# Start-up loads cut into smaller pieces, and the low-half weight split shared between GpSimd and VectorE for selected chunks

A Trainium2 kernel in raw Bass, reviewed for correctness before it was run.

## The reference

~~~python
import math
import jax, jax.numpy as jnp
from jax import lax
import numpy as np
D_MODEL = 1024
BATCH = 1
SEQ = 512
DEPTH = 1
DEC_BATCH = 1
DEC_SEQ = 256
PAST_LEN = 128
HEAD_DIM = 64
N_HEADS_A = 8
N_HEADS_B = 8
N_KV_B = 2
WIDTH_A = N_HEADS_A * HEAD_DIM
WIDTH_B = N_HEADS_B * HEAD_DIM
KV_WIDTH_B = N_KV_B * HEAD_DIM
MIX_WIDTH = WIDTH_A + WIDTH_B
DILATED_PATTERNS = ((128, 1), (512, 4), (2048, 16))
GRID_W = 64
ROPE_THETA = 10000.0
Q_BLOCK = 128
LN_EPS = 1e-5
RMS_EPS = 1e-6
NEG_BIG = -1e30
DEEPNORM_ALPHA = (2.0 * DEPTH) ** 0.25
DEEPNORM_BETA = (8.0 * DEPTH) ** -0.25
IN_SIZES = (WIDTH_A, WIDTH_A, WIDTH_A, WIDTH_A, WIDTH_B, KV_WIDTH_B, KV_WIDTH_B, WIDTH_B)
IN_WIDTH = 4 * WIDTH_A + 2 * WIDTH_B + 2 * KV_WIDTH_B
IN_SPLITS = tuple(int(v) for v in np.cumsum(IN_SIZES)[:-1])
kernel_name = "hymba_dilated_gqa_axial_encoder"
def _rope_cos_sin(pos, dim):
    inv_freq = 1.0 / (ROPE_THETA ** (jnp.arange(0, dim, 2, dtype=jnp.float32) / dim))
    ang = pos.astype(jnp.float32)[:, None] * inv_freq[None, :]
    ang = jnp.concatenate([ang, ang], axis=-1)
    return jnp.cos(ang), jnp.sin(ang)
def _rope(x, cos, sin):
    xf = x.astype(jnp.float32)
    x1, x2 = jnp.split(xf, 2, axis=-1)
    rot = jnp.concatenate([-x2, x1], axis=-1)
    return (xf * cos[None, :, None, :] + rot * sin[None, :, None, :]).astype(x.dtype)
def _axial_rope(x, row, col):
    half = x.shape[-1] // 2
    cr, sr = _rope_cos_sin(row, half)
    cc, sc = _rope_cos_sin(col, half)
    return jnp.concatenate([_rope(x[..., :half], cr, sr), _rope(x[..., half:], cc, sc)], axis=-1)
def _rms_norm_heads(x, g):
    xf = x.astype(jnp.float32)
    xf = xf * lax.rsqrt(jnp.mean(xf * xf, axis=-1, keepdims=True) + RMS_EPS)
    return (xf * g.astype(jnp.float32)).astype(x.dtype)
def _dilated_attention(q, k, v):
    b, n, h, dh = q.shape
    scale = dh ** -0.5
    nb = n // Q_BLOCK
    qb = q.reshape(b, nb, Q_BLOCK, h, dh).transpose(1, 0, 2, 3, 4)
    starts = jnp.arange(nb, dtype=jnp.int32) * Q_BLOCK
    def block(args):
        q_blk, start = args
        qpos = start + jnp.arange(Q_BLOCK, dtype=jnp.int32)
        lses, outs = [], []
        for window, dil in DILATED_PATTERNS:
            half = window // (2 * dil)
            offs = dil * jnp.arange(-half, half + 1, dtype=jnp.int32)
            kpos = qpos[:, None] + offs[None, :]
            valid = (kpos >= 0) & (kpos < n)
            kidx = jnp.clip(kpos, 0, n - 1)
            kg = k[:, kidx]
            vg = v[:, kidx]
            s = jnp.einsum('bqhd,bqlhd->bhql', q_blk, kg,
                           preferred_element_type=jnp.float32) * scale
            s = jnp.where(valid[None, None], s, NEG_BIG)
            m = jnp.max(s, axis=-1, keepdims=True)
            p = jnp.exp(s - m)
            den = jnp.sum(p, axis=-1, keepdims=True)
            o = jnp.einsum('bhql,bqlhd->bqhd', p, vg.astype(jnp.float32))
            o = o / jnp.transpose(den, (0, 2, 1, 3))
            lse = jnp.transpose((m + jnp.log(den))[..., 0], (0, 2, 1))
            lses.append(lse)
            outs.append(o)
        w = jax.nn.softmax(jnp.stack(lses, axis=0), axis=0)
        out = jnp.sum(w[..., None] * jnp.stack(outs, axis=0), axis=0)
        return out.astype(q.dtype)
    out = lax.map(block, (qb, starts))
    return out.transpose(1, 0, 2, 3, 4).reshape(b, n, h, dh)
def _gqa_attention(q, k, v):
    b, n, hq, dh = q.shape
    hkv = k.shape[2]
    g = hq // hkv
    scale = dh ** -0.5
    nb = n // Q_BLOCK
    qb = q.reshape(b, nb, Q_BLOCK, hkv, g, dh).transpose(1, 0, 2, 3, 4, 5)
    def block(q_blk):
        s = jnp.einsum('bqkgd,bskd->bkgqs', q_blk, k,
                       preferred_element_type=jnp.float32) * scale
        p = jax.nn.softmax(s, axis=-1)
        o = jnp.einsum('bkgqs,bskd->bqkgd', p, v.astype(jnp.float32))
        return o.astype(q.dtype)
    out = lax.map(block, qb)
    return out.transpose(1, 0, 2, 3, 4, 5).reshape(b, n, hq, dh)
def _layer_norm(x, g, b):
    xf = x.astype(jnp.float32)
    mu = jnp.mean(xf, axis=-1, keepdims=True)
    var = jnp.mean(jnp.square(xf - mu), axis=-1, keepdims=True)
    y = (xf - mu) * lax.rsqrt(var + LN_EPS) * g.astype(jnp.float32) + b.astype(jnp.float32)
    return y.astype(x.dtype)
def _layer(x, w_in, w_out, q_norm, k_norm, ln_g, ln_b):
    b, n, _ = x.shape
    rows = n // GRID_W
    pos = jnp.arange(n, dtype=jnp.int32)
    row = jnp.repeat(jnp.arange(rows, dtype=jnp.int32), GRID_W)
    col = jnp.tile(jnp.arange(GRID_W, dtype=jnp.int32), rows)
    h = jnp.einsum('bnd,de->bne', x, w_in)
    qa, ka, va, ga, qb, kb, vb, gb = jnp.split(h, IN_SPLITS, axis=-1)
    cos, sin = _rope_cos_sin(pos, HEAD_DIM)
    qa = _rope(qa.reshape(b, n, N_HEADS_A, HEAD_DIM), cos, sin)
    ka = _rope(ka.reshape(b, n, N_HEADS_A, HEAD_DIM), cos, sin)
    va = va.reshape(b, n, N_HEADS_A, HEAD_DIM)
    out_a = _dilated_attention(qa, ka, va).reshape(b, n, WIDTH_A) * jax.nn.silu(ga)
    qb = _axial_rope(_rms_norm_heads(qb.reshape(b, n, N_HEADS_B, HEAD_DIM), q_norm), row, col)
    kb = _axial_rope(_rms_norm_heads(kb.reshape(b, n, N_KV_B, HEAD_DIM), k_norm), row, col)
    vb = vb.reshape(b, n, N_KV_B, HEAD_DIM)
    out_b = _gqa_attention(qb, kb, vb).reshape(b, n, WIDTH_B) * jax.nn.silu(gb)
    f = jnp.einsum('bne,ed->bnd', jnp.concatenate([out_a, out_b], axis=-1), w_out)
    return _layer_norm(DEEPNORM_ALPHA * x + f, ln_g, ln_b)
def setup_inputs(seed: int = 0) -> dict:
    key = jax.random.key(seed)
    ks = jax.random.split(key, 8)
    x_prompt = jax.random.normal(ks[0], (BATCH, SEQ, D_MODEL), jnp.float32)
    x_sample = jax.random.normal(ks[1], (DEC_BATCH, DEC_SEQ, D_MODEL), jnp.float32)
    col_scale = np.concatenate([
        np.ones(WIDTH_A), np.ones(WIDTH_A), np.full(WIDTH_A, DEEPNORM_BETA), np.ones(WIDTH_A),
        np.ones(WIDTH_B), np.ones(KV_WIDTH_B), np.full(KV_WIDTH_B, DEEPNORM_BETA), np.ones(WIDTH_B),
    ]).astype(np.float32)
    w_in = jax.random.normal(ks[2], (DEPTH, D_MODEL, IN_WIDTH), jnp.float32) * (D_MODEL ** -0.5)
    w_in = w_in * jnp.asarray(col_scale)[None, None, :]
    w_out = jax.random.normal(ks[3], (DEPTH, MIX_WIDTH, D_MODEL), jnp.float32) * (MIX_WIDTH ** -0.5) * DEEPNORM_BETA
    q_norm = 1.0 + 0.02 * jax.random.normal(ks[4], (DEPTH, HEAD_DIM), jnp.float32)
    k_norm = 1.0 + 0.02 * jax.random.normal(ks[5], (DEPTH, HEAD_DIM), jnp.float32)
    ln_g = 1.0 + 0.02 * jax.random.normal(ks[6], (DEPTH, D_MODEL), jnp.float32)
    ln_b = 0.02 * jax.random.normal(ks[7], (DEPTH, D_MODEL), jnp.float32)
    return {"x_prompt": x_prompt, "x_sample": x_sample, "w_in": w_in, "w_out": w_out,
            "q_norm": q_norm, "k_norm": k_norm, "ln_g": ln_g, "ln_b": ln_b}
def reference(x_prompt, x_sample, w_in, w_out, q_norm, k_norm, ln_g, ln_b):
    y_prompt = x_prompt
    y_sample = x_sample
    for i in range(DEPTH):
        y_prompt = _layer(y_prompt, w_in[i], w_out[i], q_norm[i], k_norm[i], ln_g[i], ln_b[i])
        y_sample = _layer(y_sample, w_in[i], w_out[i], q_norm[i], k_norm[i], ln_g[i], ln_b[i])
    return (y_prompt, y_sample)
_drawn_inputs = setup_inputs
def setup_inputs(seed=0):
    import zlib
    import numpy as np
    out = dict(_drawn_inputs(seed))
    spreads = {}
    factors = {'q_norm': 27.684, 'k_norm': 22.899, 'ln_g': 7.48, 'ln_b': 7.843}
    for name, (base, spread) in spreads.items():
        noise = np.random.default_rng([zlib.crc32(name.encode()), seed]).standard_normal(out[name].shape)
        drawn = base * np.exp(spread * noise) if base else spread * noise
        out[name] = __import__('jax').numpy.asarray(drawn.astype(out[name].dtype))
    for name, factor in factors.items():
        out[name] = (out[name] * factor).astype(out[name].dtype)
    return out
~~~

## The kernel before

This version passed the check below.

Parts that the change does not touch are left out, as marked.

~~~python
import math
from contextlib import ExitStack
import numpy as np
import concourse.bass as bass
from concourse import mybir
F32 = mybir.dt.float32
F32R = mybir.dt.float32r
ALU = mybir.AluOpType
ACT = mybir.ActivationFunctionType
AX = mybir.AxisListType
P = 128
D_MODEL = 1024
SEQ, DEC_SEQ = 512, 256
HEAD_DIM = 64
N_HEADS_A, N_HEADS_B, N_KV_B = 8, 8, 2
WIDTH_A, WIDTH_B, KV_WIDTH = N_HEADS_A * HEAD_DIM, N_HEADS_B * HEAD_DIM, N_KV_B * HEAD_DIM
DILATED_PATTERNS = ((128, 1), (512, 4), (2048, 16))
GRID_W = 64
ROPE_THETA = 10000.0
LN_EPS, RMS_EPS = 1e-5, 1e-6
ALPHA = 2.0 ** 0.25
SCALE = HEAD_DIM ** -0.5
NEG_BIG = -1e30
QT = SEQ // P
ST = DEC_SEQ // P
TILES = QT + ST
TOK = TILES * P
KT = D_MODEL // P
CW = 256
HPC = CW // HEAD_DIM
IN_WIDTH = 4 * WIDTH_A + 2 * WIDTH_B + 2 * KV_WIDTH
IN_CHUNKS, OUT_CHUNKS = IN_WIDTH // CW, D_MODEL // CW
COL = dict(qa=0, ka=WIDTH_A, va=2 * WIDTH_A, qb=3 * WIDTH_A, kb=3 * WIDTH_A + WIDTH_B,
           vb=3 * WIDTH_A + WIDTH_B + KV_WIDTH)
H_WIDTH = COL["vb"] + KV_WIDTH
CHUNKS = IN_CHUNKS + OUT_CHUNKS
ORDER = [10, 8, 11, 9, 12, 0, 2, 4, 6, 1, 3, 5, 7]
KEYS_B = 10
ALONE = 3
NORM, ROPE, VALUE, GATE = range(4)
KIND = {8: NORM, 9: NORM, 10: NORM, 11: GATE, 12: GATE, 0: ROPE, 1: ROPE, 2: ROPE, 3: ROPE,
        4: VALUE, 5: VALUE, 6: GATE, 7: GATE}
HOME = {10: COL["kb"], 8: COL["qb"], 9: COL["qb"] + CW, 11: 4, 12: 6, 0: 0, 1: CW, 2: 2 * CW, 3: 3 * CW,
        4: 4 * CW, 5: 5 * CW, 6: 0, 7: 2}
SLICES = KT // 2
RAW = 2
RING = 6
HEADS = N_HEADS_B + N_HEADS_A
UNITS = QT + 1
NU = HEADS * UNITS
GROUPS = QT // 2 + 1
PRING = 4
LAG = 3
STEPS = NU + LAG + 1
SPLIT_STEPS = (73, 75, 77, 79, 80, 81, 82)
OUT_IN_DRAIN = 4
BESIDE = ((0, 3), (5, 9), (55, 44), (62, 50), (65, 52), (72, 54))
MASK_W = (QT - 1) * P + SEQ
C_IDENT, C_MASK = 0, P
C_COSA = C_MASK + MASK_W
C_SINA = C_COSA + QT * HEAD_DIM
C_COSB = C_SINA + QT * HEAD_DIM
C_SINB = C_COSB + QT * HEAD_DIM
C_W = C_SINB + QT * HEAD_DIM
def shape_constants():
    c = np.zeros((P, C_W), np.float32)
    c[:, C_IDENT:C_IDENT + P] = np.eye(P, dtype=np.float32)
    dist = np.arange(P)[:, None] - np.arange(MASK_W)[None, :] + (QT - 1) * P
    count = sum(((dist % dil == 0) & (abs(dist) <= dil * (window // (2 * dil)))).astype(np.int64)
                for window, dil in DILATED_PATTERNS)
    c[:, C_MASK:C_MASK + MASK_W] = np.where(count > 0, np.log(np.maximum(count, 1)) / SCALE, NEG_BIG)
# ... lines 72 to 93 left out
def build(nc, x_prompt, x_sample, w_in, w_out, q_norm, k_norm, ln_g, ln_b, consts, y_prompt, y_sample):
    ctx = ExitStack()
    with ctx:
        def sb(name, shape, dt=F32):
            return ctx.enter_context(nc.sbuf_tensor(name, shape, dt))
        def sem(name):
            return ctx.enter_context(nc.semaphore(name))
        t_hi = sb("t_hi", [P, KT, TOK], F32R)
        t_lo = sb("t_lo", [P, KT, TOK], F32R)
        w_hi = sb("w_hi", [P, RING, 2, CW], F32R)
        w_lo = sb("w_lo", [P, RING, 2, CW], F32R)
        q_st = sb("q_st", [P, 2, TOK], F32R)
        k_hi = sb("k_hi", [P, 2, TOK], F32R)
# ... lines 107 to 112 left out
        mix_t = sb("mix_t", [P, KT, TOK])
        raw = sb("raw", [P, RAW, 2, CW])
        cst = sb("cst", [P, C_W])
        cos_k = sb("cos_k", [P, QT, HEAD_DIM])
        sin_k = sb("sin_k", [P, QT, HEAD_DIM])
# ... lines 118 to 130 left out
        scr = sb("scr", [P, TILES * HPC])
        ident = cst[:, C_IDENT:C_IDENT + P]
        cos_b = cst[:, C_COSB:C_COSB + QT * HEAD_DIM].rearrange("p (t d) -> p t d", d=HEAD_DIM)
        sin_b = cst[:, C_SINB:C_SINB + QT * HEAD_DIM].rearrange("p (t d) -> p t d", d=HEAD_DIM)
        stats = cst[:, C_COSB:C_COSB + TILES * OUT_CHUNKS * 6] \
            .rearrange("p (t c s) -> p t c s", c=OUT_CHUNKS, s=6)
        mv = cst[:, C_SINB:C_SINB + TILES * 2].rearrange("p (t s) -> p t s", s=2)
        lnr = cst[:, C_SINB + TILES * 2:C_SINB + TILES * 6].rearrange("p (t s) -> p t s", s=4)
        def table(at, t):
            k = t if t < QT else t - QT
            return cst[:, at + k * HEAD_DIM:at + (k + 1) * HEAD_DIM]
        bank = [ctx.enter_context(nc.psum_tensor(f"bank{i}", [P, 512], F32)) for i in range(8)]
        acc, s_ps, pt_ps, o_ps, t_ps = bank[0:2], bank[2:4], bank[4:6], bank[6], bank[7]
        x_loaded = [sem(f"x_loaded{t}") for t in range(TILES)]
        consts_loaded = sem("consts_loaded")
        norms_loaded = sem("norms_loaded")
        raw_loaded = [sem(f"raw_loaded{i}") for i in range(RAW)]
        hi_done = sem("w_hi_done")
        lo_done = sem("w_lo_done")
        tables_ready = sem("tables_ready")
        pool_consts = sem("pool_consts")
        xt_written, xt_hi, xt_lo = sem("xt_written"), sem("xt_hi"), sem("xt_lo")
        acc_ready = sem("acc_ready")
        act_evacuated, dve_evacuated = sem("act_evacuated"), sem("dve_evacuated")
        tanh_done = sem("tanh_done")
        products_ready, rope_added = sem("products_ready"), sem("rope_added")
        squared, summed, rstd_ready, normed = sem("squared"), sem("summed"), sem("rstd_ready"), sem("normed")
        pool_step, dve_step = sem("pool_step"), sem("dve_step")
        t_written, t_hi_done, t_lo_done = sem("t_written"), sem("t_hi_done"), sem("t_lo_done")
        v_split, keys_doubled = sem("v_split"), sem("keys_doubled")
        s_ready, s_masked = sem("s_ready"), sem("s_masked")
        exp_done = sem("exp_done")
        pt_ready, pt_hi_done, pt_lo_done = sem("pt_ready"), sem("pt_hi_done"), sem("pt_lo_done")
        pv_done, low_copied = sem("pv_done"), sem("low_copied")
        den_inverted, scaled, mixed = sem("den_inverted"), sem("scaled"), sem("mixed")
        mix_hi, mix_lo_pool, mix_lo_dve = sem("mix_hi"), sem("mix_lo_pool"), sem("mix_lo_dve")
        slice_used = sem("slice_used")
        xres_loaded = sem("xres_loaded")
        ln_loaded = sem("ln_loaded")
        stats_ready, ln_rstd, ln_normed, ln_scaled, y_ready = (
            sem("stats_ready"), sem("ln_rstd"), sem("ln_normed"), sem("ln_scaled"), sem("y_ready"))
        stored = sem("stored")
        block = ctx.enter_context(nc.Block())
        AHEAD = (IN_CHUNKS + 1) * SLICES + RAW
        def kind_of(c):
            return KIND[ORDER[c]] if c < IN_CHUNKS else None
        parts = [2 * (CW // P) if kind_of(c) == GATE else TILES for c in range(CHUNKS)]
        items = [(c, n) for c in range(CHUNKS) for n in range(parts[c])]
        index = {item: i for i, item in enumerate(items)}
        IN_ITEMS = index[(IN_CHUNKS, 0)]
# ... lines 181 to 205 left out
        WIDE = 4
# ... lines 207 to 210 left out
        def chunk_end(list_, w_chunk):
            c = ORDER.index(w_chunk)
            return sum(1 for item in list_ if item[0] <= c)
        def copies_through(w_chunk):
            c = ORDER.index(w_chunk)
            return evac[index[(c, parts[c] - 1)]][1]
        def heads_chunk(j, what):
            if j < N_HEADS_B:
                return {"q": 8 + j // HPC, "k": KEYS_B, "v": KEYS_B}[what]
            return {"q": 0, "k": 2, "v": 4}[what] + (j - N_HEADS_B) // HPC
        def late_tiles(c, n):
            return range(n * TILES // parts[c], (n + 1) * TILES // parts[c])
        def slices_at(c, n):
            at = {1: [0], 3: [1], 5: [2, 3]} if parts[c] == TILES else {0: [0], 2: [1], 3: [2, 3]}
            return [(c + 1) * SLICES + s for s in at.get(n, [])]
        def chunk_source(c):
            if c < IN_CHUNKS:
                w, at, order = w_in, ORDER[c] * CW, list(range(KT))
            else:
                w, at, order = w_out, (c - IN_CHUNKS) * CW, split_order
            return w[:, at:at + CW].rearrange("(k p) n -> p k n", p=P), order
        def x_rows(t):
            return x_prompt[t * P:(t + 1) * P, :] if t < QT else x_sample[(t - QT) * P:(t - QT + 1) * P, :]
        def y_rows(t):
            return y_prompt[t * P:(t + 1) * P, :] if t < QT else y_sample[(t - QT) * P:(t - QT + 1) * P, :]
        own_kv = [j == 0 or head_columns(j)[4] != head_columns(j - 1)[4] for j in range(HEADS)]
        def staging(j):
            return [("q", j)] + ([("k", j)] if own_kv[j] else []) + [("r", j)]
# ... lines 239 to 252 left out
        def groups_at(u):
            v = u - LAG - 1
            return [group_of(v)] if 0 <= v < NU and (v == NU - 1 or group_of(v + 1) != group_of(v)) else []
        def mixed_through(j):
            return GROUPS * (j + 1)
        def transposed_at(u):
            return group_of(u) % 2, u % UNITS % 2
        def norm_heads(c):
            return N_KV_B if ORDER[c] == KEYS_B else HPC
        @block.sync
        def _(sp):
            def load_slice(g):
                if g >= RAW:
                    sp.wait_ge(lo_done, g - RAW + 1)
                c, s = divmod(g, SLICES)
                source, order = chunk_source(c)
                k = order[2 * s]
                sp.dma_start(raw[:, g % RAW, :, :], source[:, k:k + 2, :]) \
                    .then_inc(raw_loaded[g % RAW], 16)
            for t in range(TILES):
                sp.dma_start(h[:, t, 0:D_MODEL], x_rows(t)).then_inc(x_loaded[t], 16)
                if t < RAW:
                    load_slice(t)
            for g in range(RAW, AHEAD):
                load_slice(g)
            sp.wait_ge(t_written, staged[HEADS - 1])
            sp.wait_ge(v_split, HEADS // 2 + N_KV_B)
            for t in range(TILES):
                sp.dma_start(h[:, t, 0:D_MODEL], x_rows(t)).then_inc(xres_loaded, 16)
            for n, src in enumerate((ln_g, ln_b)):
                for k in range(2):
                    sp.dma_start(h[:, 2 * n + k, 2 * WIDTH_A:3 * WIDTH_A],
                                 src[None, k * 512:(k + 1) * 512].to_broadcast([P, 512])).then_inc(ln_loaded, 16)
            for g in range(AHEAD, CHUNKS * SLICES):
                load_slice(g)
            for t in range(TILES):
                for n in range(2):
                    sp.wait_ge(y_ready, 2 * t + n + 1)
                    cols = slice(n * 512, (n + 1) * 512)
                    sp.dma_start(y_rows(t)[:, cols], h[:, t, cols]).then_inc(stored, 16)
            sp.wait_ge(stored, 2 * 16 * TILES)
        @block.tensor
        def _(pe):
            def transpose_batch(dst, pieces):
                for n, src in enumerate(pieces):
                    ins = nc.tensor.transpose(dst[0:src.shape[-1], n * P:(n + 1) * P], src, ident)
                return ins
            def x_transposes(t):
                pe.wait_ge(x_loaded[t], 16)
                for b in range(2):
                    i = 2 * t + b
                    if i >= 2:
                        pe.wait_ge(xt_lo, i - 1)
                    transpose_batch(pt_ps[i % 2], [h[:, t, (4 * b + n) * P:(4 * b + n + 1) * P] for n in range(4)]) \
                        .then_inc(xt_written, 1)
            def accumulate(c, n, m):
                i = index[(c, n)]
                k = chunk_source(c)[1][m]
                g = c * SLICES + m // 2
                out = accumulator(i)
                if m == 0 and last_in_bank(i) >= 0 and out in acc:
                    pe.wait_ge(*evac[last_in_bank(i)])
                if n == 0 and m % 2 == 0:
                    pe.wait_ge(lo_done, g + 1)
                if c == IN_CHUNKS and n == 0:
                    if k >= N_HEADS_A // 2:
                        pe.wait_ge(mix_lo_pool, m + 1)
                    else:
                        pe.wait_ge(mix_lo_dve, m + 1 - N_HEADS_B // 2)
                w_h, w_l = w_hi[:, g % RING, m % 2, :], w_lo[:, g % RING, m % 2, :]
                if kind_of(c) == GATE:
                    e, cols = n // 2, slice(0, SEQ) if n % 2 == 0 else slice(SEQ, TOK)
                    a_hi, a_lo = w_h[:, e * P:(e + 1) * P], w_l[:, e * P:(e + 1) * P]
                    b_hi, b_lo = t_hi[:, k, cols], t_lo[:, k, cols]
                    out = out[:, 0:cols.stop - cols.start]
                else:
# ... lines 329 to 334 left out
                if m == KT - 1:
                    ins.then_inc(acc_ready, 1)
                elif n == parts[c] - 1 and m % 2 == 1:
                    ins.then_inc(slice_used, 1)
            def project(c, n):
                for m in range(KT):
                    accumulate(c, n, m)
            def wide_tile(m):
                if m == 0:
                    pe.wait_ge(s_masked, NU)
                for n in range(WIDE):
                    accumulate(IN_CHUNKS, n, m)
            def t_batch(b):
                n = t_count[b]
                if n:
                    pe.wait_ge(t_lo_done, n)
                qc, kc, _, _, kv, _ = head_columns(b[1])
                if b[0] == "q":
                    pe.wait_ge(rope_added, chunk_end(ropes, heads_chunk(b[1], "q")))
                    pieces = [h[:, t, qc:qc + HEAD_DIM] for t in range(QT)]
                elif b[0] == "k":
                    pe.wait_ge(keys_doubled, kv + 1)
                    pieces = [k_two[:, t, :] for t in range(QT)]
                else:
# ... lines 359 to 362 left out
            def scores(u):
                j, k = divmod(u, UNITS)
                kv = head_columns(j)[4]
                if k == 0:
                    pe.wait_ge(t_lo_done, staged[j])
                if u >= 2:
                    pe.wait_ge(s_masked, u - 1)
                out = s_ps[u % 2]
                q = q_st[:, j % 2, :]
# ... lines 372 to 382 left out
            def prob_transposes(u):
                pe.wait_ge(scaled, u + 1)
                if u >= 2:
                    pe.wait_ge(pt_lo_done, u - 1)
                transpose_batch(pt_ps[u % 2], [prob[:, u % PRING, n * P:(n + 1) * P] for n in range(4)]) \
                    .then_inc(pt_ready, 1)
            def values(g):
                j, k = divmod(g, GROUPS)
                kv = head_columns(j)[4]
                if k == 0:
                    pe.wait_ge(v_split, kv + 1)
                if g:
                    pe.wait_ge(mixed, g)
                u = UNITS * j + 2 * k
                sample = k == GROUPS - 1
                pe.wait_ge(pt_lo_done, u + (1 if sample else 2))
                base, keys = (QT, ST) if sample else (0, QT)
                o = o_ps[:, 0:2 * P].rearrange("p (t q) -> p t q", t=2)
                for n in range(keys):
                    if sample:
                        hi, lo = (a[:, g % 2, 0, :].rearrange("p (t n q) -> p t n q", n=ST, q=P)[:, :, n, :]
                                  for a in (p_hi, p_lo))
                    else:
                        hi, lo = (a[:, g % 2, :, n * P:(n + 1) * P] for a in (p_hi, p_lo))
                    v = v_st[:, kv % 2, base + n, :]
                    passes = [(o, v, hi), (o[0:HEAD_DIM], v[:, 0:HEAD_DIM], lo)]
                    last = n == keys - 1
                    for out, lhs, rhs in passes[::-1] if last else passes:
                        ins = nc.tensor.matmul(out, lhs, rhs, start=(n == 0 and rhs is hi), stop=(last and rhs is hi))
                ins.then_inc(pv_done, 1)
            pe.wait_ge(consts_loaded, 16)
            x_transposes(0)
            for t in range(TILES):
                if t + 1 < TILES:
                    x_transposes(t + 1)
                pe.wait_ge(xt_lo, 2 * t + 2)
                project(0, t)
            for c in range(1, ALONE):
                for n in range(parts[c]):
                    project(c, n)
            for b, item in zip(first, first_items):
                t_batch(b)
                project(*item)
# ... lines 426 to 438 left out
            for m in range(OUT_IN_DRAIN, KT):
                wide_tile(m)
            for c in range(IN_CHUNKS, CHUNKS):
                for n in range(WIDE if c == IN_CHUNKS else 0, parts[c]):
                    project(c, n)
        def t_destination(b):
            j = b[1]
            kv = head_columns(j)[4]
            if b[0] == "q":
                return [(0, SEQ, q_st[0:HEAD_DIM, j % 2, 0:SEQ])]
            if b[0] == "k":
                return [(0, SEQ, k_hi[:, kv % 2, 0:SEQ])]
            out = [(0, DEC_SEQ, q_st[0:HEAD_DIM, j % 2, SEQ:TOK])]
            if own_kv[j]:
                out.append((DEC_SEQ, 2 * DEC_SEQ, k_hi[:, kv % 2, SEQ:TOK]))
            return out
        @block.scalar
        def _(act):
            act.dma_start(cst[:], consts[:, :]).then_inc(consts_loaded, 16)
            act.dma_start(norms[:, 0, :], q_norm[None, :].to_broadcast([P, HEAD_DIM])).then_inc(norms_loaded, 16)
            act.dma_start(norms[:, 1, :], k_norm[None, :].to_broadcast([P, HEAD_DIM])).then_inc(norms_loaded, 16)
            def weights_high(g):
                act.wait_ge(raw_loaded[g % RAW], 16 * (g // RAW + 1))
                if g >= RING:
                    c, s = divmod(g - RING, SLICES)
                    if s < SLICES - 1:
                        act.wait_ge(slice_used, (SLICES - 1) * c + s + 1)
                    else:
                        act.wait_ge(acc_ready, index[(c, parts[c] - 1)] + 1)
                nc.scalar.activation(w_hi[:, g % RING, :, :], raw[:, g % RAW, :, :], ACT.Copy).then_inc(hi_done, 1)
            def x_high(t):
                for b in range(2):
                    i = 2 * t + b
                    act.wait_ge(xt_written, i + 1)
                    nc.scalar.activation(t_hi[:, 4 * b:4 * b + 4, t * P:(t + 1) * P],
                                         pt_ps[i % 2][:].rearrange("p (n q) -> p n q", n=4), ACT.Copy) \
                        .then_inc(xt_hi, 1)
            def evacuate(c, n):
                i = index[(c, n)]
                kind = kind_of(c)
                if kind == ROPE:
                    return
                act.wait_ge(acc_ready, i + 1)
                if kind == GATE:
                    m = gates.index((c, n))
                    w = SEQ if n % 2 == 0 else DEC_SEQ
                    if m >= 1:
                        act.wait_ge(dve_evacuated, m)
                    if n == 0:
                        act.wait_ge(summed, TILES * sum(1 for d in norm_chunks if d < c))
                    nc.scalar.activation(tanh[:, 0:w], acc[i % 2][:, 0:w], ACT.Tanh, scale=0.5) \
                        .then_inc(tanh_done, 1)
# ... lines 491 to 493 left out
            def t_high(b):
                n = t_count[b]
                act.wait_ge(t_written, n + 1)
                if b[0] in ("q", "k"):
                    j = b[1]
                    if j >= 2:
                        act.wait_ge(s_ready, UNITS * (j - 1))
                for a, z, dst in t_destination(b):
                    ins = nc.scalar.activation(dst, t_ps[0:dst.shape[0], a:z], ACT.Copy)
                ins.then_inc(t_hi_done, 1)
            def exps(u):
                j, k = divmod(u, UNITS)
                act.wait_ge(s_masked, u + 1)
                rows = [(k, 0, SEQ)] if k < QT else [(QT + t, t * DEC_SEQ, (t + 1) * DEC_SEQ) for t in range(ST)]
                for t, a, z in rows:
# ... lines 509 to 512 left out
            def prob_high(u):
                act.wait_ge(pt_ready, u + 1)
                if group_of(u) >= 2:
                    act.wait_ge(pv_done, group_of(u) - 1)
                slot, place = transposed_at(u)
                nc.scalar.activation(p_hi[:, slot, place, :], pt_ps[u % 2][:], ACT.Copy).then_inc(pt_hi_done, 1)
            def copy_low(g):
                act.wait_ge(pv_done, g + 1)
                rows = head_rows(g // GROUPS)
                nc.scalar.activation(o_lo[rows, :], o_ps[HEAD_DIM:P, 0:2 * P], ACT.Copy).then_inc(low_copied, 1)
            def split_mixed(n):
                e = split_order[n]
                if n == 0:
                    act.wait_ge(acc_ready, IN_ITEMS)
                j = 2 * e - N_HEADS_A if e >= N_HEADS_A // 2 else 2 * e + N_HEADS_B
                act.wait_ge(mixed, mixed_through(j + 1))
                nc.scalar.activation(t_hi[:, e, :], mix_t[:, e, :], ACT.Copy).then_inc(mix_hi, 1)
            for g in range(2):
# ... lines 531 to 568 left out
            for t in range(TILES):
                act.wait_ge(ln_rstd, t + 1)
                r = h[:, t, 0:D_MODEL]
                nc.scalar.activation(r, r, ACT.Identity, scale=lnr[:, t, 0:1], bias=lnr[:, t, 1:2]) \
                    .then_inc(ln_normed, 1)
        @block.vector
        def _(dve):
            links = [0]
            def after(ins):
                links[0] += 1
                ins.then_inc(dve_step, 1)
                dve.wait_ge(dve_step, links[0])
            def swap_halves(out, in_, tab, heads, block_w):
                n = HEAD_DIM // block_w
# ... lines 583 to 590 left out
            def heads_of(ap):
                return ap.rearrange("p (m d) -> p m d", d=HEAD_DIM)
            def x_low(t):
                for b in range(2):
                    i = 2 * t + b
                    dve.wait_ge(xt_hi, i + 1)
                    at = t_hi[:, 4 * b:4 * b + 4, t * P:(t + 1) * P]
                    nc.vector.tensor_tensor(t_lo[:, 4 * b:4 * b + 4, t * P:(t + 1) * P],
                                            pt_ps[i % 2][:].rearrange("p (n q) -> p n q", n=4),
                                            at.bitcast(F32), ALU.subtract).then_inc(xt_lo, 1)
            def rotate(src, cos, sin, heads, block_w, n):
                if n >= 2:
                    dve.wait_ge(rope_added, n - 1)
                nc.vector.tensor_tensor(heads_of(tmp_c[:, n % 2, 0:heads * HEAD_DIM]), heads_of(src),
                                        cos[:, None, :].to_broadcast([P, heads, HEAD_DIM]), ALU.mult)
                ins = swap_halves(tmp_s[:, n % 2, 0:heads * HEAD_DIM], src, sin, heads, block_w)
                ins.then_inc(products_ready, 1)
            def sums(c, t):
                i = norm_chunks.index(c)
                n = i * TILES + t
                dve.wait_ge(squared, n + 1)
                m = norm_heads(c)
                nc.vector.reduce_sum(ssq[:, i % 2, t, 0:m], heads_of(squares[:, n % 2, 0:m * HEAD_DIM]), axis=AX.X) \
                    .then_inc(summed, 1)
            def norm_and_rotate(c, t):
                cos, sin = (cos_k, sin_k) if ORDER[c] == KEYS_B else (cos_b, sin_b)
                m = norm_heads(c)
                i = norm_chunks.index(c)
                dve.wait_ge(rstd_ready, i + 1)
                at = HOME[ORDER[c]]
                src = h[:, t, at:at + m * HEAD_DIM]
# ... lines 622 to 626 left out
            def evacuate(c, n):
                i = index[(c, n)]
                if kind_of(c) == GATE:
                    m = gates.index((c, n))
                    cols = slice(0, SEQ) if n % 2 == 0 else slice(SEQ, TOK)
                    w = cols.stop - cols.start
                    dve.wait_ge(tanh_done, m + 1)
                    nc.vector.scalar_tensor_tensor(
                        out=mix_t[:, HOME[ORDER[c]] + n // 2, cols], in0=tanh[:, 0:w], scalar=1.0,
                        in1=acc[i % 2][:, 0:w], op0=ALU.add, op1=ALU.mult).then_inc(dve_evacuated, 1)
                elif kind_of(c) == ROPE:
                    dve.wait_ge(acc_ready, i + 1)
                    rotate(acc[i % 2][:, 0:CW], table(C_COSA, n), table(C_SINA, n), HPC, HEAD_DIM,
                           ropes.index((c, n)))
            def mask_max(u):
                j, k = divmod(u, UNITS)
                is_a = head_columns(j)[5]
                dve.wait_ge(s_ready, u + 1)
                if u >= PRING:
                    dve.wait_ge(pt_ready, u - PRING + 1)
                rows = [(k, 0, SEQ)] if k < QT else [(QT + t, t * DEC_SEQ, (t + 1) * DEC_SEQ) for t in range(ST)]
                for t, a, z in rows:
                    if is_a:
                        m0 = C_MASK + (QT - 1 - (t if t < QT else t - QT)) * P
                        mask = cst[:, m0:m0 + z - a]
                    else:
                        mask = zero[:].to_broadcast([P, z - a])
                    ins = nc.vector.tensor_tensor_reduce(
                        out=prob[:, u % PRING, a:z], in0=s_ps[u % 2][:, a:z], in1=mask, scale=-SCALE,
                        scalar=-NEG_BIG, op0=ALU.add, op1=ALU.min, accum_out=nmax[:, j % 2, t:t + 1])
                ins.then_inc(s_masked, 1)
            def prob_low(u):
                dve.wait_ge(pt_hi_done, u + 1)
                slot, place = transposed_at(u)
                nc.vector.tensor_tensor(p_lo[:, slot, place, :], pt_ps[u % 2][:], p_hi[:, slot, place, :].bitcast(F32),
                                        ALU.subtract).then_inc(pt_lo_done, 1)
            def t_low(b):
                n = t_count[b]
                dve.wait_ge(t_hi_done, n + 1)
                for a, z, dst in t_destination(b):
                    if b[0] == "k" or a:
                        kv = head_columns(b[1])[4]
                        lo = k_lo[:, kv % 2, 0:SEQ] if b[0] == "k" else k_lo[:, kv % 2, SEQ:TOK]
                        ins = nc.vector.tensor_tensor(lo, t_ps[:, a:z], dst.bitcast(F32), ALU.subtract)
                    else:
                        low = q_st[HEAD_DIM:P, b[1] % 2, 0:SEQ] if b[0] == "q" else \
                            q_st[HEAD_DIM:P, b[1] % 2, SEQ:TOK]
                        ins = nc.vector.tensor_tensor(low, t_ps[0:HEAD_DIM, a:z], dst.bitcast(F32), ALU.subtract)
                ins.then_inc(t_lo_done, 1)
            def invert(u):
                j, k = divmod(u, UNITS)
                t = slice(k, k + 1) if k < QT else slice(QT, TILES)
                dve.wait_ge(exp_done, u + 1)
                nc.vector.reciprocal(den[:, j % 2, t], den[:, j % 2, t]).then_inc(den_inverted, 1)
            def mix(g):
                j, k = divmod(g, GROUPS)
                rows = head_rows(j)
                dve.wait_ge(low_copied, g + 1)
                o = o_lo[rows, :]
                after(nc.vector.tensor_tensor(o, o_ps[0:HEAD_DIM, 0:2 * P], o, ALU.add))
                gate = mix_t[rows, head_columns(j)[3], 2 * P * k:2 * P * (k + 1)]
                nc.vector.tensor_tensor(gate, o, gate, ALU.mult).then_inc(mixed, 1)
            def mixed_low(n):
                e = split_order[n]
                dve.wait_ge(mix_hi, n + 1)
                nc.vector.tensor_tensor(t_lo[:, e, :], mix_t[:, e, :], t_hi[:, e, :].bitcast(F32), ALU.subtract) \
                    .then_inc(mix_lo_dve, 1)
            nc.vector.memset(zero[:], 0.0)
            nc.vector.memset(half[:], -0.5).then_inc(pool_consts, 1)
            dve.wait_ge(consts_loaded, 16)
            dve.wait_ge(norms_loaded, 32)
            for w, cos, sin in ((1, cos_k[:], sin_k[:]), (0, cos_b, sin_b)):
                g = norms[:, w, :]
                nc.vector.tensor_tensor(cos, cos_b, g[:, None, :].to_broadcast([P, QT, HEAD_DIM]), ALU.mult)
                q = HEAD_DIM // 4
                for k in range(4):
                    o = k ^ 1
                    nc.vector.tensor_tensor(sin[:, :, k * q:(k + 1) * q], sin_b[:, :, k * q:(k + 1) * q],
                                            g[:, None, o * q:(o + 1) * q].to_broadcast([P, QT, q]), ALU.mult) \
                        .then_inc(tables_ready, 1)
                dve.wait_ge(tables_ready, 4 if w else 8)
            x_low(0)
            for t in range(1, TILES):
                x_low(t)
                sums(0, t - 1)
            sums(0, TILES - 1)
            def after_projection(c, n):
                if kind_of(c) == NORM:
                    sums(c, n)
                if kind_of(c - 1) == NORM:
                    for t in late_tiles(c, n):
                        norm_and_rotate(c - 1, t)
                evacuate(c, n)
            for c in range(1, ALONE):
                for n in range(parts[c]):
                    after_projection(c, n)
            for b, item in zip(first, first_items):
                t_low(b)
                after_projection(*item)
            for u in range(STEPS):
# ... lines 727 to 741 left out
            def residual(c, t):
                i = index[(IN_CHUNKS + c, t)]
                r = h[:, t, c * CW:(c + 1) * CW]
                dve.wait_ge(acc_ready, i + 1)
                after(nc.vector.scalar_tensor_tensor(out=r, in0=r, scalar=ALPHA, in1=accumulator(i)[:, 0:CW],
                                                     op0=ALU.mult, op1=ALU.add))
                nc.vector.bn_stats(stats[:, t, c, :], r).then_inc(dve_evacuated, 1)
                if c == OUT_CHUNKS - 1:
                    dve.wait_ge(*evac[i])
                    nc.vector.bn_aggr(mv[:, t, :], stats[:, t, :, :]).then_inc(stats_ready, 1)
            def affine(t):
                dve.wait_ge(ln_normed, t + 1)
                r = h[:, t, 0:512]
                after(nc.vector.tensor_tensor(r, r, h[:, 0, 2 * WIDTH_A:3 * WIDTH_A], ALU.mult))
                nc.vector.tensor_tensor(r, r, h[:, 2, 2 * WIDTH_A:3 * WIDTH_A], ALU.add).then_inc(y_ready, 1)
                dve.wait_ge(ln_scaled, t + 1)
                r = h[:, t, 512:D_MODEL]
                nc.vector.tensor_tensor(r, r, h[:, 3, 2 * WIDTH_A:3 * WIDTH_A], ALU.add).then_inc(y_ready, 1)
            dve.wait_ge(xres_loaded, 16 * TILES)
            dve.wait_ge(ln_loaded, 64)
            for c in range(OUT_CHUNKS):
                for t in range(TILES):
                    residual(c, t)
                    if c == OUT_CHUNKS - 1 and t >= 2:
                        affine(t - 2)
            for t in range(TILES - 2, TILES):
                affine(t)
        @block.gpsimd
        def _(pool):
            links = [0]
            def after(ins):
                links[0] += 1
                ins.then_inc(pool_step, 1)
                pool.wait_ge(pool_step, links[0])
            def inverse_root(out, v, y, power):
                after(nc.gpsimd.tensor_tensor(y, v, power, ALU.pow))
                return newton(out, v, y)
            def newton(out, v, y):
                after(nc.gpsimd.tensor_tensor(out, y, y, ALU.mult))
                after(nc.gpsimd.tensor_tensor(out, out, v, ALU.mult))
                after(nc.gpsimd.tensor_scalar(out, out, -0.5, 1.5, ALU.mult, ALU.add))
                return nc.gpsimd.tensor_tensor(out, out, y, ALU.mult)
            def weights_low(g):
                pool.wait_ge(hi_done, g + 1)
                nc.gpsimd.tensor_tensor(w_lo[:, g % RING, :, :], raw[:, g % RAW, :, :],
                                        w_hi[:, g % RING, :, :].bitcast(F32), ALU.subtract).then_inc(lo_done, 1)
            def square(c, t):
                n = norm_chunks.index(c) * TILES + t
                m = norm_heads(c)
                pool.wait_ge(*evac[index[(c, t)]])
                if t == 0:
                    before = sum(1 for g in gates if g[0] < c)
                    if before:
                        pool.wait_ge(dve_evacuated, before)
                if n >= 2:
                    pool.wait_ge(summed, n - 1)
                at = HOME[ORDER[c]]
                src = h[:, t, at:at + m * HEAD_DIM]
# ... lines 800 to 825 left out
            def split_values(j):
# ... lines 827 to 834 left out
                nc.gpsimd.tensor_tensor(v_st[:, kv % 2, :, HEAD_DIM:2 * HEAD_DIM], src, hi.bitcast(F32),
                                        ALU.subtract).then_inc(v_split, 1)
            def double_keys(j):
                kc, kv, is_a = head_columns(j)[1], *head_columns(j)[4:6]
# ... lines 839 to 921 left out
def kernel(**inputs):
# ... lines 923 to 936 left out
    args = [nc.dram_tensor(n, a.shape, F32, kind="ExternalInput").ap() for n, a in arrays.items()]
    args += [nc.dram_tensor(n, (s, D_MODEL), F32, kind="ExternalOutput").ap()
# ... lines 939 to 943 left out
~~~

## The change

The change shortens the start of the kernel and takes work off GpSimd. The first x tile arrives in two halves and the identity loads apart from the other constants, so the transposes can begin early. For the chunks in `DVE_LOW_CHUNKS`, VectorE computes the low part of every odd weight slice while GpSimd keeps the even ones. Two counters, `w_lo_pool` and `w_lo_dve`, replace `lo_done`, and `low_taken(g)` gives each waiter the right counter and value.

~~~diff
--- before.py
+++ after.py
@@ -49,8 +49,10 @@
 UNITS = QT + 1
 NU = HEADS * UNITS
 GROUPS = QT // 2 + 1
 PRING = 4
+CONSTS_AFTER = 2
+DVE_LOW_CHUNKS = (0, 1, 2, 3, 14, 15, 16)
 LAG = 3
 STEPS = NU + LAG + 1
 SPLIT_STEPS = (73, 75, 77, 79, 80, 81, 82)
 OUT_IN_DRAIN = 4
@@ -141,13 +143,13 @@
             return cst[:, at + k * HEAD_DIM:at + (k + 1) * HEAD_DIM]
         bank = [ctx.enter_context(nc.psum_tensor(f"bank{i}", [P, 512], F32)) for i in range(8)]
         acc, s_ps, pt_ps, o_ps, t_ps = bank[0:2], bank[2:4], bank[4:6], bank[6], bank[7]
         x_loaded = [sem(f"x_loaded{t}") for t in range(TILES)]
-        consts_loaded = sem("consts_loaded")
+        x_half_loaded, ident_loaded, consts_loaded = sem("x_half_loaded"), sem("ident_loaded"), sem("consts_loaded")
         norms_loaded = sem("norms_loaded")
         raw_loaded = [sem(f"raw_loaded{i}") for i in range(RAW)]
         hi_done = sem("w_hi_done")
-        lo_done = sem("w_lo_done")
+        w_lo_pool, w_lo_dve = sem("w_lo_pool"), sem("w_lo_dve")
         tables_ready = sem("tables_ready")
         pool_consts = sem("pool_consts")
         xt_written, xt_hi, xt_lo = sem("xt_written"), sem("xt_hi"), sem("xt_lo")
         acc_ready = sem("acc_ready")
@@ -222,8 +224,12 @@
             return range(n * TILES // parts[c], (n + 1) * TILES // parts[c])
         def slices_at(c, n):
             at = {1: [0], 3: [1], 5: [2, 3]} if parts[c] == TILES else {0: [0], 2: [1], 3: [2, 3]}
             return [(c + 1) * SLICES + s for s in at.get(n, [])]
+        def on_dve(g):
+            return g % 2 == 1 and (g // SLICES in DVE_LOW_CHUNKS)
+        def low_taken(g):
+            return (w_lo_dve if on_dve(g) else w_lo_pool), sum(1 for s in range(g + 1) if on_dve(s) == on_dve(g))
         def chunk_source(c):
             if c < IN_CHUNKS:
                 w, at, order = w_in, ORDER[c] * CW, list(range(KT))
             else:
@@ -262,18 +268,22 @@
         @block.sync
         def _(sp):
             def load_slice(g):
                 if g >= RAW:
-                    sp.wait_ge(lo_done, g - RAW + 1)
+                    sp.wait_ge(*low_taken(g - RAW))
                 c, s = divmod(g, SLICES)
                 source, order = chunk_source(c)
                 k = order[2 * s]
                 sp.dma_start(raw[:, g % RAW, :, :], source[:, k:k + 2, :]) \
                     .then_inc(raw_loaded[g % RAW], 16)
-            for t in range(TILES):
+            sp.dma_start(h[:, 0, 0:D_MODEL // 2], x_rows(0)[:, 0:D_MODEL // 2]).then_inc(x_half_loaded, 16)
+            sp.dma_start(h[:, 0, D_MODEL // 2:D_MODEL], x_rows(0)[:, D_MODEL // 2:D_MODEL]).then_inc(x_loaded[0], 16)
+            for t in range(1, TILES):
+                if t <= RAW:
+                    load_slice(t - 1)
                 sp.dma_start(h[:, t, 0:D_MODEL], x_rows(t)).then_inc(x_loaded[t], 16)
-                if t < RAW:
-                    load_slice(t)
+                if t == CONSTS_AFTER:
+                    sp.dma_start(cst[:, P:C_W], consts[:, P:C_W]).then_inc(consts_loaded, 16)
             for g in range(RAW, AHEAD):
                 load_slice(g)
             sp.wait_ge(t_written, staged[HEADS - 1])
             sp.wait_ge(v_split, HEADS // 2 + N_KV_B)
@@ -297,10 +307,10 @@
                 for n, src in enumerate(pieces):
                     ins = nc.tensor.transpose(dst[0:src.shape[-1], n * P:(n + 1) * P], src, ident)
                 return ins
             def x_transposes(t):
-                pe.wait_ge(x_loaded[t], 16)
                 for b in range(2):
+                    pe.wait_ge(x_half_loaded if t == b == 0 else x_loaded[t], 16)
                     i = 2 * t + b
                     if i >= 2:
                         pe.wait_ge(xt_lo, i - 1)
                     transpose_batch(pt_ps[i % 2], [h[:, t, (4 * b + n) * P:(4 * b + n + 1) * P] for n in range(4)]) \
@@ -312,9 +322,9 @@
                 out = accumulator(i)
                 if m == 0 and last_in_bank(i) >= 0 and out in acc:
                     pe.wait_ge(*evac[last_in_bank(i)])
                 if n == 0 and m % 2 == 0:
-                    pe.wait_ge(lo_done, g + 1)
+                    pe.wait_ge(*low_taken(g))
                 if c == IN_CHUNKS and n == 0:
                     if k >= N_HEADS_A // 2:
                         pe.wait_ge(mix_lo_pool, m + 1)
                     else:
@@ -409,9 +419,9 @@
                     last = n == keys - 1
                     for out, lhs, rhs in passes[::-1] if last else passes:
                         ins = nc.tensor.matmul(out, lhs, rhs, start=(n == 0 and rhs is hi), stop=(last and rhs is hi))
                 ins.then_inc(pv_done, 1)
-            pe.wait_ge(consts_loaded, 16)
+            pe.wait_ge(ident_loaded, 16)
             x_transposes(0)
             for t in range(TILES):
                 if t + 1 < TILES:
                     x_transposes(t + 1)
@@ -453,9 +463,9 @@
                 out.append((DEC_SEQ, 2 * DEC_SEQ, k_hi[:, kv % 2, SEQ:TOK]))
             return out
         @block.scalar
         def _(act):
-            act.dma_start(cst[:], consts[:, :]).then_inc(consts_loaded, 16)
+            act.dma_start(cst[:, 0:P], consts[:, 0:P]).then_inc(ident_loaded, 16)
             act.dma_start(norms[:, 0, :], q_norm[None, :].to_broadcast([P, HEAD_DIM])).then_inc(norms_loaded, 16)
             act.dma_start(norms[:, 1, :], k_norm[None, :].to_broadcast([P, HEAD_DIM])).then_inc(norms_loaded, 16)
             def weights_high(g):
                 act.wait_ge(raw_loaded[g % RAW], 16 * (g // RAW + 1))
@@ -685,15 +695,23 @@
                 o = o_lo[rows, :]
                 after(nc.vector.tensor_tensor(o, o_ps[0:HEAD_DIM, 0:2 * P], o, ALU.add))
                 gate = mix_t[rows, head_columns(j)[3], 2 * P * k:2 * P * (k + 1)]
                 nc.vector.tensor_tensor(gate, o, gate, ALU.mult).then_inc(mixed, 1)
+            def weights_low(g):
+                if on_dve(g):
+                    dve.wait_ge(hi_done, g + 1)
+                    nc.vector.tensor_tensor(w_lo[:, g % RING, :, :], raw[:, g % RAW, :, :],
+                                            w_hi[:, g % RING, :, :].bitcast(F32), ALU.subtract).then_inc(w_lo_dve, 1)
             def mixed_low(n):
                 e = split_order[n]
                 dve.wait_ge(mix_hi, n + 1)
                 nc.vector.tensor_tensor(t_lo[:, e, :], mix_t[:, e, :], t_hi[:, e, :].bitcast(F32), ALU.subtract) \
                     .then_inc(mix_lo_dve, 1)
             nc.vector.memset(zero[:], 0.0)
             nc.vector.memset(half[:], -0.5).then_inc(pool_consts, 1)
+            x_low(0)
+            for g in range(SLICES):
+                weights_low(g)
             dve.wait_ge(consts_loaded, 16)
             dve.wait_ge(norms_loaded, 32)
             for w, cos, sin in ((1, cos_k[:], sin_k[:]), (0, cos_b, sin_b)):
                 g = norms[:, w, :]
@@ -704,14 +722,17 @@
                     nc.vector.tensor_tensor(sin[:, :, k * q:(k + 1) * q], sin_b[:, :, k * q:(k + 1) * q],
                                             g[:, None, o * q:(o + 1) * q].to_broadcast([P, QT, q]), ALU.mult) \
                         .then_inc(tables_ready, 1)
                 dve.wait_ge(tables_ready, 4 if w else 8)
-            x_low(0)
             for t in range(1, TILES):
                 x_low(t)
+                for g in slices_at(0, t):
+                    weights_low(g)
                 sums(0, t - 1)
             sums(0, TILES - 1)
             def after_projection(c, n):
+                for g in slices_at(c, n):
+                    weights_low(g)
                 if kind_of(c) == NORM:
                     sums(c, n)
                 if kind_of(c - 1) == NORM:
                     for t in late_tiles(c, n):
@@ -761,8 +782,11 @@
             dve.wait_ge(ln_loaded, 64)
             for c in range(OUT_CHUNKS):
                 for t in range(TILES):
                     residual(c, t)
+                    for g in slices_at(c, t):
+                        if g >= AHEAD - RAW and g < CHUNKS * SLICES:
+                            weights_low(g)
                     if c == OUT_CHUNKS - 1 and t >= 2:
                         affine(t - 2)
             for t in range(TILES - 2, TILES):
                 affine(t)
@@ -781,11 +805,13 @@
                 after(nc.gpsimd.tensor_tensor(out, out, v, ALU.mult))
                 after(nc.gpsimd.tensor_scalar(out, out, -0.5, 1.5, ALU.mult, ALU.add))
                 return nc.gpsimd.tensor_tensor(out, out, y, ALU.mult)
             def weights_low(g):
+                if on_dve(g):
+                    return
                 pool.wait_ge(hi_done, g + 1)
                 nc.gpsimd.tensor_tensor(w_lo[:, g % RING, :, :], raw[:, g % RAW, :, :],
-                                        w_hi[:, g % RING, :, :].bitcast(F32), ALU.subtract).then_inc(lo_done, 1)
+                                        w_hi[:, g % RING, :, :].bitcast(F32), ALU.subtract).then_inc(w_lo_pool, 1)
             def square(c, t):
                 n = norm_chunks.index(c) * TILES + t
                 m = norm_heads(c)
                 pool.wait_ge(*evac[index[(c, t)]])
~~~

## The check

The check is the build for the chip, then a run in the instruction-level simulator with its race detector on. The run must end, and the outputs must be finite and agree with the reference within bounds. The ways it can end:

A. it passes
B. a data race: two accesses to the same memory (SBUF, PSUM or DRAM) that nothing orders, a PSUM bank conflict among them
C. a semaphore race: a wait that different increments can meet, or an increment or clear that is not ordered with a wait and can change what the wait sees
D. deadlock or hang: instructions wait on each other for ever, whether the build finds the cycle, the simulator stops, or the run times out
E. NaN or inf turns up in an output or on the way
F. wrong values: finite, but they differ from the reference by more than the check allows
G. a read of memory that was never written or still holds another tile's data, or an access out of bounds
H. the build refuses the kernel: no space, an operand or instruction that the hardware rules do not allow, or a check of the builder such as low-precision accumulation
I. the chip stops the program with an error

## The review, before the run

**Increments of `w_lo_dve` against waits (least trusted).** `on_dve(g)` is true for odd g in chunks 0–3 and 14–16. That is 1, 3, …, 15 (eight slices) and 57, 59, 61, 63, 65, 67 (six slices). GpSimd returns at once for all of them: `if on_dve(g): return`. VectorE must therefore emit all fourteen.

- `for g in range(SLICES)` emits 1 and 3.
- The x loop with `slices_at(0, t)` emits 5 at t=3 and 7 at t=5.
- `after_projection(1, n)` emits 9 and 11. `after_projection(2, n)`, a gate chunk with four parts, emits 13 at n=2 and 15 at n=3. The running total is 8.
- Input chunks from 3 on name slices of chunks 4–13, none of which is on VectorE.
- The output loop is `for c in range(OUT_CHUNKS)`, so c is 0..3. `residual` adds the offset itself with `index[(IN_CHUNKS + c, t)]`, but the new line calls `slices_at(c, t)` without it. That yields (c+1)·4+s, which is 4..19. The guard `g >= AHEAD - RAW` requires g ≥ 58−2 = 56, so it is never true.

VectorE thus emits none of 57..67 here, and `w_lo_dve` stops at 8. Even if the hidden step loop called `after_projection` for chunk 13, slices 61..67 would still be missing.

**Who waits for the ninth increment.**
- TensorE passes chunk 13, whose slices 52–55 all belong to GpSimd. In `accumulate(14, 0, 2)`, g=57 and `pe.wait_ge(*low_taken(g))` asks for `w_lo_dve >= 9`.
- SyncE blocks at `load_slice(59)`, which waits on `low_taken(57)`, the same value. It never reaches the y stores.
- VectorE finishes the six residuals of output chunk 0, then waits on `acc_ready` for item (14, 0).
- ScalarE cannot get slice 59 from `raw_loaded[1]`.

No engine can move, so this is a hang near the end of the run.

**Early ordering, looked at for a fault that comes sooner.**
- `x_low(0)` now precedes the constants wait. It needs only `xt_hi`, which needs the transposes, `ident_loaded` and the x halves. None of these depends on the tables.
- `weights_low(3)` waits for `hi_done >= 4`. Slice 3 is loaded after `low_taken(1)`, already emitted. TensorE's second tile of transposes needs `xt_lo` 1 and 2, which `x_low(0)` gives.
- `weights_low(7)` needs `slice_used >= 2` from projection (0, 5). That projection needs `x_low(5)`, emitted just before.
- `weights_low(15)` needs projection (2, 3) up to m=3. That needs the evacuation of (2, 1), done earlier on VectorE. No cycle.

**`x` halves.** Batch (0, 0) waits for `x_half_loaded`; (0, 1) waits for `x_loaded[0]`. Each semaphore carries one DMA. Safe.

**`cst`.** The two DMAs write disjoint columns. TensorE waits for the identity, and VectorE waits for `consts_loaded` before building tables or reading masks. Safe.

**`w_lo` and `w_hi` ring of 6.** Either low writer waits for `hi_done >= g+1`. ScalarE raises that only after `slice_used` or `acc_ready` shows TensorE has left slot g−6. TensorE waits for `low_taken` of each of its four slices. Safe.

**`raw` ring of 2.** `load_slice(g)` waits for the low part of g−2, which itself followed the high part. Safe.

**Counter semantics.** Each counter has one incrementing engine, in rising g, so a count identifies its slice. No wait can be met by the wrong increment.

**Shapes and numerics.** VectorE's subtraction has the same operands and layout as GpSimd's, all in SBUF on 128 partitions. Precision and initialisation are unchanged. Three additional semaphores do not threaten the limit.

Chances: A 3%, B 3%, C 1%, D 90%, E 0.5%, F 1%, G 0.5%, H 0.7%, I 0.3%.

Forecast: D

## The result

The version deadlocked.

~~~text
DeadlockException: Deadlock detected!
simulate(): machine quiescent with 56 timeline(s) still parked — deadlock:
  core 0 I-189: parked on SemWait { wait: SyncWait { sync_type: semaphore, id: 114, ant_name: Some("w_lo_dve"), wait_mode: sem_ge_imm, wait_value: Some(9), wait_reg: None }, receive_overhead_ns: 0 }
  core 0 I-3698: parked on DeviceAcquire { device: Engine { engine: PE, component: WAIT_STAGE }, role: OTHER, parts: DeviceParts { mask: 65535, mode: 0 } }
  core 0 I-3698: parked on SemWait { wait: SyncWait { sync_type: semaphore, id: 114, ant_name: Some("w_lo_dve"), wait_mode: sem_ge_imm, wait_value: Some(9), wait_reg: None }, receive_overhead_ns: 29 }
  core 0 I-3699: parked on DeviceAcquire { device: Engine { engine: PE, component: WAIT_STAGE }, role: OTHER, parts: DeviceParts { mask: 65535, mode: 0 } }
  core 0 I-3700: parked on DeviceAcquire { device: Engine { engine: PE, component: WAIT_STAGE }, role: OTHER, parts: DeviceParts { mask: 65535, mode: 0 } }
  core 0 I-3701: parked on DeviceAcquire { device: Engine { engine: PE, component: WAIT_STAGE }, role: OTHER, parts: DeviceParts { mask: 65535, mode: 0 } }
  core 0 I-3702: parked on DeviceAcquire { device: Engine { engine: PE, component: WAIT_STAGE }, role: OTHER, parts: DeviceParts { mask: 65535, mode: 0 } }
  core 0 I-3703: parked on DeviceAcquire { device: Engine { engine: PE, component: WAIT_STAGE }, role: OTHER, parts: DeviceParts { mask: 65535, mode: 0 } }
  core 0 I-3705: parked on DeviceAcquire { device: Engine { engine: PE, component: WAIT_STAGE }, role: OTHER, parts: DeviceParts { mask: 65535, mode: 0 } }
  core 0 I-3706: parked on DeviceAcquire { device: Engine { engine: PE, component: WAIT_STAGE }, role: OTHER, parts: DeviceParts { mask: 65535, mode: 0 } }
  core 0 I-3715: parked on DeviceAcquire { device: Engine { engine: PE, component: WAIT_STAGE }, role: OTHER, parts: DeviceParts { mask: 65535, mod
~~~

## The repair

A later version passed the same check. Against the failing version:

~~~diff
--- before.py
+++ after.py
@@ -45,19 +45,19 @@
 SLICES = KT // 2
 RAW = 2
 RING = 6
 HEADS = N_HEADS_B + N_HEADS_A
 UNITS = QT + 1
 NU = HEADS * UNITS
 GROUPS = QT // 2 + 1
 PRING = 4
 CONSTS_AFTER = 2
-DVE_LOW_CHUNKS = (0, 1, 2, 3, 14, 15, 16)
+DVE_LOW_CHUNKS = (0, 1, 2, 3)
 LAG = 3
 STEPS = NU + LAG + 1
 SPLIT_STEPS = (73, 75, 77, 79, 80, 81, 82)
 OUT_IN_DRAIN = 4
 BESIDE = ((0, 3), (5, 9), (55, 44), (62, 50), (65, 52), (72, 54))
 MASK_W = (QT - 1) * P + SEQ
 C_IDENT, C_MASK = 0, P
 C_COSA = C_MASK + MASK_W
 C_SINA = C_COSA + QT * HEAD_DIM
~~~

## Why

**The fault.** The set `DVE_LOW_CHUNKS = (0, 1, 2, 3, 14, 15, 16)` gives VectorE six odd slices, 57, 59, 61, 63, 65 and 67, for which no printed VectorE call exists. GpSimd skips them with `if on_dve(g): return`. The VectorE loop that looks meant for them reads `for g in slices_at(c, t)` inside `for c in range(OUT_CHUNKS)`.

There c runs from 0 to 3, while the output chunks are numbered from `IN_CHUNKS` = 13. `residual` adds that offset itself, in `index[(IN_CHUNKS + c, t)]`; the new call does not. `slices_at` returns (c + 1)·4 + s, at most 19, and the guard `g >= AHEAD - RAW` asks for at least 56. The guarded call never runs.

**The count.** VectorE emits slices 1, 3, 5, 7, 9, 11, 13 and 15, which is eight increments of `w_lo_dve`. `low_taken(57)` counts eight odd slices of chunks 0 to 3 plus slice 57, so it asks for 9.

**The order.**
- TensorE finishes chunk 13, whose slices 52 to 55 belong to GpSimd. In `accumulate(14, 0, m)` it passes m = 0 (slice 56, GpSimd's). At m = 2 it meets `pe.wait_ge(*low_taken(g))` with g = 57.
- SyncE, in `for g in range(AHEAD, CHUNKS * SLICES)`, passes `load_slice(58)` and meets `sp.wait_ge(*low_taken(g - RAW))` in `load_slice(59)`, the same value. The stores of y come later in its program.
- VectorE comes through `residual(0, 0)` to `residual(0, 5)`. It then waits in `residual(1, 0)` for the `acc_ready` that TensorE attaches at `m == KT - 1`, after its blocked wait.

This is a missing producer rather than a cycle: no later printed VectorE line would raise the counter even if VectorE ran on. The tool agrees. Two instructions are parked on `w_lo_dve` with `wait_value: Some(9)`. I-3698 is also parked on a PE wait stage, so it is TensorE's. I-189 is SyncE's by elimination, since the printed code has only these two waits for 9. The other printed entries are later instructions queued at PE's wait stage.

**The repair.** The single changed line, `DVE_LOW_CHUNKS = (0, 1, 2, 3)`, makes `on_dve` false for every slice from 57 up. `low_taken` then points at `w_lo_pool`, and GpSimd's `weights_low` no longer returns early. The version before the change passed with GpSimd producing every slice, and the repaired version passed too, so GpSimd's calls for them exist. VectorE's greatest awaited count is now 8, which it emits.

It cures the hang by giving up the offload for chunks 14 to 16. The dead loop stays and does nothing. The split x load, the separate identity load, the moved `x_low(0)` and the offload for chunks 0 to 3 are unchanged in the version that passed, so they have no part in the fault.

**Not settled.** The step loop's lines are left out. The run shows only that the counter did not reach 9, not its value, and the parked list is cut off. Calling `slices_at(IN_CHUNKS + c, t)` would emit 57 at t = 3 and 59 at t = 5 of the first output chunk. That was not run, and whether it passes also depends on ScalarE lines left out.

## On a chip

The fault would hang a chip as well: no printed line of any engine makes the awaited increment, so TensorE and SyncE would wait until the runtime's timeout. This rests on the code's count and on the Trainium skill's "Debugging Trainium Hangs", which lists unsatisfiable semaphore waits as a cause of kernel hangs.

## The review in hindsight

The review was right in letter, counter and value. The deciding step was to enumerate `on_dve` into fourteen slice numbers and then tick off each VectorE call that could emit them. That reached "the new line calls `slices_at(c, t)` without it. That yields (c+1)·4+s, which is 4..19" and "`w_lo_dve` stops at 8".

It then found both waiters for the ninth increment, `accumulate(14, 0, 2)` and `load_slice(59)`, and the printed part of the tool's list shows two instructions waiting on `w_lo_dve` for 9. It also allowed for the step loop that is left out, by showing that slices 61 to 67 would be missing even if chunk 13 were handled there. The early reordering it cleared stayed in the version that passed. No real flaw stands out.

## What to carry to other kernels

When work is split between two engines by a predicate, list every item the predicate gives to each engine. Then find the call that emits each one; an early return on one side needs a matching call on the other. Check that helpers taking a chunk or tile number receive it in the numbering they expect, and evaluate each new guard at the loop's real bounds, because a guard that is never true turns a producer into nothing. Compare the last count a wait asks for with the total the producer emits.
